# A change to a kernel

A Trainium2 kernel in raw Bass. Each change is traced through the code before it is run; then its result is given, and at the end why.

## The inputs

From the reference program:

~~~python
D_MODEL = 1024
BATCH = 1
SEQ = 1024
DEPTH = 2
CHUNK = 64
Q_BLOCK = 128
F32 = jnp.float32
HEAD_DIM = 64
N_HEADS_SB = 8
N_HEADS_FOX = 8
FORGET_BIAS = 3.0
N_HEADS_DSA = 16
DSA_LATENT = 192
DSA_ROPE = 64
DSA_KEY_DIM = DSA_ROPE + DSA_LATENT
DSA_V_HEAD = 64
IDX_HEADS = 16
IDX_DIM = 64
IDX_TOPK = 256
IDX_SCALE = (IDX_HEADS * IDX_DIM) ** -0.5
ROPE_THETA = 500000.0
D_FF = 2816
CONV_WIDTH = 3
LN_EPS = 1e-5
ALPHA = (2 * DEPTH) ** 0.25
BETA = (8 * DEPTH) ** -0.25
W_IN_AB = 3 * (N_HEADS_SB + N_HEADS_FOX) * HEAD_DIM + N_HEADS_FOX
W_IN_C = N_HEADS_DSA * DSA_KEY_DIM + DSA_ROPE + DSA_LATENT + IDX_HEADS * IDX_DIM + IDX_DIM + IDX_HEADS
kernel_name = 'hybrid_stickbreak_fox_dsa_convffn'
_drawn_inputs = setup_inputs
def setup_inputs(seed: int = 0) -> dict:
    key = jax.random.key(seed)
    ks = jax.random.split(key, 32)
    nrm = lambda k, shape, scale: jax.random.normal(k, shape, F32) * scale
    offsets = jax.random.randint(ks[1], (BATCH, 1), 0, 4096, dtype=jnp.int32)
    positions = (offsets + jnp.arange(SEQ, dtype=jnp.int32)[None, :]).astype(jnp.int32)
    inp = {'x': nrm(ks[0], (BATCH, SEQ, D_MODEL), 1.0), 'positions': positions}
    d_in = D_MODEL ** -0.5
    inp['l0_w_in'] = nrm(ks[2], (D_MODEL, W_IN_AB), d_in)
    inp['l0_b_f'] = FORGET_BIAS + nrm(ks[3], (N_HEADS_FOX,), 0.1)
    inp['l0_w_o'] = nrm(ks[4], (D_MODEL, D_MODEL), d_in * BETA)
    inp['l0_ln1_g'] = 1.0 + nrm(ks[5], (D_MODEL,), 0.02)
    inp['l0_ln1_b'] = nrm(ks[6], (D_MODEL,), 0.02)
    inp['l0_w_up'] = nrm(ks[7], (D_MODEL, 2 * D_FF), d_in)
    inp['l0_conv_w'] = nrm(ks[8], (CONV_WIDTH, D_FF), CONV_WIDTH ** -0.5)
    inp['l0_conv_b'] = nrm(ks[9], (D_FF,), 0.02)
    inp['l0_w_down'] = nrm(ks[10], (D_FF, D_MODEL), D_FF ** -0.5 * BETA)
    inp['l0_ln2_g'] = 1.0 + nrm(ks[11], (D_MODEL,), 0.02)
    inp['l0_ln2_b'] = nrm(ks[12], (D_MODEL,), 0.02)
    inp['l1_w_in'] = nrm(ks[13], (D_MODEL, W_IN_C), d_in)
    inp['l1_w_uv'] = nrm(ks[14], (N_HEADS_DSA, DSA_LATENT, DSA_V_HEAD), DSA_LATENT ** -0.5)
    inp['l1_w_o'] = nrm(ks[15], (N_HEADS_DSA * DSA_V_HEAD, D_MODEL), (N_HEADS_DSA * DSA_V_HEAD) ** -0.5 * BETA)
    inp['l1_ln1_g'] = 1.0 + nrm(ks[16], (D_MODEL,), 0.02)
    inp['l1_ln1_b'] = nrm(ks[17], (D_MODEL,), 0.02)
    inp['l1_w_up'] = nrm(ks[18], (D_MODEL, 2 * D_FF), d_in)
    inp['l1_conv_w'] = nrm(ks[19], (CONV_WIDTH, D_FF), CONV_WIDTH ** -0.5)
    inp['l1_conv_b'] = nrm(ks[20], (D_FF,), 0.02)
    inp['l1_w_down'] = nrm(ks[21], (D_FF, D_MODEL), D_FF ** -0.5 * BETA)
    inp['l1_ln2_g'] = 1.0 + nrm(ks[22], (D_MODEL,), 0.02)
    inp['l1_ln2_b'] = nrm(ks[23], (D_MODEL,), 0.02)
    return inp
def setup_inputs(seed=0):
    import zlib
    import numpy as np
    out = dict(_drawn_inputs(seed))
    spreads = {}
    factors = {'l0_b_f': 64.0,
     'l0_conv_b': 8.0,
     'l0_ln2_g': 2.688,
     'l1_ln1_g': 2.785,
     'l1_ln1_b': 2.782,
     'l1_conv_b': 8.0,
     'l1_ln2_g': 7.971,
     'l1_ln2_b': 8.211}
    for name, (base, spread) in spreads.items():
        noise = np.random.default_rng([zlib.crc32(name.encode()), seed]).standard_normal(out[name].shape)
        drawn = base * np.exp(spread * noise) if base else spread * noise
        out[name] = __import__('jax').numpy.asarray(drawn.astype(out[name].dtype))
    for name, factor in factors.items():
        out[name] = (out[name] * factor).astype(out[name].dtype)
    return out
~~~

## The kernel

This version passes the check below. Parts that the changes do not touch are left out, as marked.

~~~python
import numpy as np
from contextlib import ExitStack
import concourse.bass as bass
from concourse import mybir
F32 = mybir.dt.float32
BF16 = mybir.dt.bfloat16
I32 = mybir.dt.int32
ALU = mybir.AluOpType
ACT = mybir.ActivationFunctionType
AX = mybir.AxisListType
P = 128
D_MODEL = 1024
SEQ = 1024
DEPTH = 2
KT = D_MODEL // P
TB = SEQ // P
HALF = SEQ // 2
CHUNK = 64
HEAD_DIM = 64
N_SB = 8
N_FOX = 8
N_PAIRS = (N_SB + N_FOX) // 2
N_DSA = 16
LATENT = 192
ROPE = 64
# ... lines 26 to 30 left out
SB_SCALE = float(HEAD_DIM) ** -0.5
# ... lines 32 to 43 left out
BLOCKS = LATE_BLOCKS + EARLY_BLOCKS
GROUP = TB // 2
STEPS = 16
# ... lines 47 to 57 left out
def trailing(pair, slot, kind, prev, lag, after_turn=None):
# ... lines 59 to 65 left out
def wait_if(eng, semaphore, value):
    if not isinstance(value, int) or value > 0:
        eng.wait_ge(semaphore, value)
def wait_apart(eng, always, *waits):
    values = [(s, v if isinstance(v, int) else eng.to_reg(v)) for s, v in waits]
    eng.wait_ge(*always)
    for s, v in values:
        wait_if(eng, s, v)
# ... lines 74 to 76 left out
        self.base, self.used_base = dict(uses), dict(used)
        self.order, self.per_iter = [], {s: 0 for s in range(SLOTS)}
        for slot, _ in pieces:
# ... lines 80 to 88 left out
        slot = self.slot(n)
        return self.base[slot] + i * self.per_iter[slot] + self.order[n]
    def used(self, n, i):
        slot = self.slot(n)
        return self.used_base[slot] + i * self.per_iter[slot] + self.order[n]
def program(nc, t_in, out):
    with ExitStack() as ctx:
        start = (nc.sbuf_base + 63) // 64 * 64
        KB = 1024
        limit = nc.sbuf_usable_end - start
        def sb(name, shape, dt, at):
# ... lines 100 to 102 left out
        class Room:
            def __init__(self, at):
                self.at = at
            def __call__(self, name, shape, dt):
                t = sb(name, shape, dt, self.at)
                self.at += (int(np.prod(shape[1:])) * (2 if dt == BF16 else 4) + 31) // 32 * 32
                return t
        layer_sems = []
        def sem(name):
            layer_sems.append(nc.alloc_semaphore(name))
            return layer_sems[-1]
# ... lines 114 to 138 left out
        res_at = wroom.at
        x_res = wroom("x_res", [P, TB, D_MODEL], F32)
        arena = wroom.at
        ps = ctx.enter_context(nc.psum_tensor("ps", [P, 8, 512], F32))
# ... lines 143 to 151 left out
        feed_qkv = Feed(uses, used, lambda n, i: t_in["l0_qkv"][3 * i + n], [(0, 1024), (1, 1024), (2, 1024)],
                        N_PAIRS, counted=False)
# ... lines 154 to 171 left out
        def load_piece(sp, feed, n, i):
            slot, cols = feed.pieces[n]
            sp.wait_ge(w_split[slot], feed.use(n, i))
            sp.dma_start(w_stage[slot][:, 0:cols], feed.dram(n, i)).then_inc(w_loaded[slot], 16)
# ... lines 176 to 187 left out
        def split_piece(pool, feed, n, i):
            slot, cols = feed.pieces[n]
# ... lines 190 to 194 left out
            pool.tensor_tensor(w_lo[slot][:, 0:cols], w_stage[slot][:, 0:cols], w_hi[slot][:, 0:cols],
                               ALU.subtract).then_inc(w_split[slot], 1)
# ... lines 197 to 220 left out
        def row_product(pe, feed, n, bank, act_hi, act_lo, b, k, tiles):
            slot = feed.slot(n)
            rows = slice(b * P, (b + 1) * P)
# ... lines 224 to 238 left out
        def product_part(pe, feed, n, h, ks):
            slot, bank = feed.slot(n), 2 * n
# ... lines 241 to 248 left out
        def run_phases(*phases):
            with nc.Block() as block:
                @block.sync
                def _(sp):
# ... lines 253 to 255 left out
                def _(pool):
# ... lines 257 to 259 left out
                def _(pe):
# ... lines 261 to 263 left out
                def _(act):
# ... lines 265 to 267 left out
                def _(dve):
                    for p in phases:
                        p["vector"](dve)
        room = Room(arena)
        xt_f = room("xt_f", [P, KT, SEQ], F32)
        rope_rows = room("rope_rows", [P, 4], F32)
        wf_f = room("wf_f", [P, KT, 8], F32)
        wf_hi = room("wf_hi", [P, KT, 8], BF16)
        wf_lo = room("wf_lo", [P, KT, 8], BF16)
# ... lines 277 to 289 stand in the diff
        s_const = sem("const_step")
# ... lines 291 to 297 stand in the diff
        pi_b = float(np.floor(rest * 2 ** 17) / 2 ** 17)
        pi_c = float(np.float32(rest - pi_b))
        magic = 1.5 * 2 ** 23
# ... lines 301 to 307 left out
        def start_scalar(act):
# ... lines 309 to 312 left out
            for k in range(KT):
                act.wait_ge(s_xt[k], 16)
                act.activation(xt_hi[:, k, :], xt_f[:, k, :], ACT.Copy).then_inc(s_xh, 1)
# ... lines 316 to 325 left out
        def start_gpsimd(pool):
            steps = 0
            def done(ins):
                nonlocal steps
                steps += 1
                ins.then_inc(s_const, 1)
            done(pool.memset(ident[:, :], 0.0))
# ... lines 333 to 342 stand in the diff
            done(pool.affine_select(out=mask_strict[:, :], in_=mask_strict[:, :], compare_op=ALU.is_gt,
# ... lines 344 to 354 stand in the diff
            pool.tensor_tensor(wf_lo[:, :, :], wf_f[:, :, :], wf_hi[:, :, :], ALU.subtract).then_inc(s_wfl, 1)
            split_piece(pool, feed_qkv, 0, 0)
            split_piece(pool, feed_qkv, 1, 0)
            split_piece(pool, feed_qkv, 2, 0)
        def start_tensor(pe):
            pe.wait_ge(s_wfl, 1)
            for k in range(KT):
                pe.wait_ge(s_xl, k + 1)
                for h in range(2):
                    for m, (w, a) in enumerate(((wf_hi, xt_hi), (wf_hi, xt_lo), (wf_lo, xt_hi))):
                        mm = pe.matmul(ps[0:8, h, :], w[:, k, :], a[:, k, h * HALF:(h + 1) * HALF],
# ... lines 366 to 371 stand in the diff
            rotary_angles(dve, 0)
            gstep = 0
            def gthen(ins):
                nonlocal gstep
                gstep += 1
                ins.then_inc(s_gdve, 1)
                dve.wait_ge(s_gdve, gstep)
            dve.wait_ge(s_gact, 1)
# ... lines 380 to 393 stand in the diff
        prob = [low(f"prob{b}", [P, SEQ], F32) for b in range(2)]
        assert low.at <= arena
        room = Room(arena)
        mix_hi = room("mix_hi", [P, KT, SEQ], BF16)
        mix_lo = room("mix_lo", [P, KT, SEQ], BF16)
# ... lines 399 to 408 stand in the diff
            ("pos_f", "angle", "turns", "rope_c", "rope_s")]
        pt_hi = [room("pt_hi0", [P, TB, 512], BF16), room("pt_hi1", [P, TB // 2, 512], BF16)]
        pt_lo = [room("pt_lo0", [P, TB, 512], BF16), room("pt_lo1", [P, TB // 2, 512], BF16)]
        s_qk = sem("scores_ready")
        s_sfree = sem("score_bank_read")
        s_r, s_ab, s_e, s_ln, s_sc, s_sub = [sem(n) for n in
            ("relu_ready", "abs_ready", "exp_ready", "log1p_ready", "suffix_ready", "exponent_ready")]
        s_mx, s_nm, s_ri = sem("max_ready"), sem("neg_max_ready"), sem("inverse_ready")
        s_ph = sem("prob_hi_written")
# ... lines 418 to 424 stand in the diff
        def proj_half(pe, e, pair, units):
            n, bank = e // 2, proj_bank(e, pair)
            first = isinstance(pair, int) and pair == 0
            for u in units:
# ... lines 429 to 433 left out
                if e < 4:
                    h = e % 2
                    wh, wl = w_hi[n][:, u * P:(u + 1) * P], w_lo[n][:, u * P:(u + 1) * P]
                    for m, (w, a) in enumerate(((wh, xt_hi), (wh, xt_lo), (wl, xt_hi))):
                        mm = pe.matmul(ps[:, bank, :], w, a[:, u, h * HALF:(h + 1) * HALF],
# ... lines 439 to 448 left out
        def proj_slot(pe, slot, pair):
            for e, slots in enumerate(half_slots):
                if slot in slots:
                    at, of = slots.index(slot), len(slots)
                    proj_half(pe, e, pair, range((8 * at + of - 1) // of, (8 * at + 8 + of - 1) // of))
        def proj_ends(slot, pair, project, first):
            if slot == 0 and not first:
                return [(5, pair)]
            return [(e, pair + 1) for e, slots in enumerate(half_slots) if project and slots[-1] + 1 == slot]
        def proj_dst(e, pair):
            if e < 4:
                hi, lo = ((nq_hi, nq_lo), (nk_hi, nk_lo))[e // 2]
                cols = slice(e % 2 * HALF, (e % 2 + 1) * HALF)
                return hi[:, cols], lo[:, cols], ps[:, proj_bank(e, pair), :]
            hv = e - 4
            return (nv_hi[:, 4 * hv:4 * hv + 4, :], nv_lo[:, 4 * hv:4 * hv + 4, :],
                    ps[:, proj_bank(e, pair), :].rearrange("p (b n) -> p b n", b=4))
        def proj_evac_hi(act, e, pair):
# ... lines 467 to 473 stand in the diff
        def proj_evac_lo(dve, e, pair):
            hi, lo, src = proj_dst(e, pair)
            dve.wait_ge(s_pjh, 6 * pair + e + 1)
            dve.tensor_tensor(lo, src, hi, ALU.subtract).then_inc(s_pjl, 1)
        def make_current_qk(dve, hh, pair):
            wait_if(dve, s_qk, STEPS * (pair - 1) + 8 * (hh + 1))
            dve.wait_ge(s_pjl, 6 * pair + 4)
# ... lines 481 to 494 stand in the diff
                return [(at, 0, i + 1)]
            return [(at, 0, 4), (at + 1, 4, i - 3)]
        def group_end(t):
            return t % 8 // 4 if t % 4 == 3 else None
        class Turning:
            def __init__(self, tag, prob, parts, pt_hi, pt_lo, group_done):
                self.prob, self.parts = prob, parts
                self.pt_hi, self.pt_lo, self.group_done = pt_hi, pt_lo, group_done
                self.made = sem(f"{tag}_turned")
                self.hi = sem(f"{tag}_turned_hi")
                self.lo = sem(f"{tag}_turned_lo")
                assert BATCHES % 2 == 0
            def turn(self, pe, pair, t, weights, ready, in_parts):
                pe.wait_ge(weights, ready)
                for n, j0, m in batch_list(t):
                    wait_if(pe, self.lo, BATCHES * pair + n - 1)
                    for j in range(m):
                        dst, cols = ps[:, 5 + n % 2, j * P:(j + 1) * P], slice((j0 + j) * P, (j0 + j + 1) * P)
# ... lines 513 to 518 left out
            def views(self, t, n, j0, m):
                g, qs = t % 8 // 4, query_block(t) % 4 * P
                src = ps[:, 5 + n % 2, 0:m * P].rearrange("p (b n) -> p b n", b=m)
                return self.pt_hi[g][:, j0:j0 + m, qs:qs + P], self.pt_lo[g][:, j0:j0 + m, qs:qs + P], src
            def write_hi(self, act, pair, t):
                for n, j0, m in batch_list(t):
                    hi, _, src = self.views(t, n, j0, m)
# ... lines 526 to 528 left out
                    act.activation(hi, src, ACT.Copy).then_inc(self.hi, 1)
            def write_lo(self, dve, pair, t):
                for n, j0, m in batch_list(t):
                    hi, lo, src = self.views(t, n, j0, m)
                    dve.wait_ge(self.hi, BATCHES * pair + n + 1)
                    dve.tensor_tensor(lo, src, hi, ALU.subtract).then_inc(self.lo, 1)
# ... lines 535 to 537 left out
        parts0 = [[sb(f"prob_{n}{b}", [P, SEQ], BF16, z_at[b] + 2 * KB * a) for a, n in enumerate(("hi", "lo"))]
                  for b in range(4)]
        turning = Turning("att0", prob, parts0, pt_hi, pt_lo, s_pv)
        def slots_of(kind, prev, last):
            return range(STEPS if kind else TURN_LAG[prev] + last)
        def group_in(slot, after_turn, pair, kind, prev):
            k, p, t = trailing(pair, slot, kind, prev, None, after_turn)
            if not k or group_end(t) is None:
                return None
            return p, 2 * (t // 8) + group_end(t)
        def pair_tensor(pe, pair, kind, prev, project):
            for slot in slots_of(kind, prev, 5):
# ... lines 550 to 560 stand in the diff
                        bank = ps[:, 2 * (t % 2) + c // 512, :]
# ... lines 562 to 573 stand in the diff
                    mm.then_inc(s_qk, 1)
                    if project:
                        proj_slot(pe, slot, pair + 1)
                for part, cuts in enumerate((((0, 3), (0, 1)), ((3, TB), (1, TB // 2)))):
                    found = group_in(slot, 2 + part, pair, kind, prev)
                    if not found:
                        continue
                    p, group = found
                    hh, g = group // 2, group % 2
                    if g == 0 and part == 0:
# ... lines 584 to 597 stand in the diff
                    opening_product(pe, slot, 1, feed_o0, mix_hi, mix_lo, (s_ol, 4 * (N_PAIRS - 1)),
                                    (s_sfree, STEPS * N_PAIRS))
                kind_then, p, t = trailing(pair, slot, kind, prev, None, 0)
                if prev is None and kind_then and t == 0:
                    pe.wait_ge(s_pjl, 6)
                if kind_then == "sb":
                    turning.turn(pe, p, t, s_wsb, STEPS * p + t + 1, False)
                elif kind_then == "fox":
# ... lines 606 to 613 stand in the diff
                t, n = slot, (query_block(slot) + 1) * P
                for e, p in proj_ends(slot, pair, project, prev is None) if kind else ():
                    proj_evac_hi(act, e, p)
                turned, p, at = trailing(pair, slot, kind, prev, None, 1)
                if turned:
                    if prev is None and at == 0:
                        act.wait_ge(s_tabst, 64)
                    turning.write_hi(act, p, at)
# ... lines 622 to 630 stand in the diff
                    act.activation(score_z[t % 4][:, 0:n], banks(2 * (t % 2))[:, 0:n], ACT.Copy,
                                   scale=SB_SCALE).then_inc(s_sfree, 1)
                two_back, p2, t2 = trailing(pair, slot, kind, prev, 2)
                n2 = (query_block(t2) + 1) * P
                if two_back == "fox":
                    act.wait_ge(s_ri, STEPS * (p2 - N_SB // 2) + t2 + 1)
                    wait_if(act, turning.made, turning.prob_free(p2, t2))
                    act.activation(parts0[t2 % 4][0][:, 0:n2], prob[t2 % 4][:, 0:n2], ACT.Copy,
                                   scale=row_inv[:, t2 % 4:t2 % 4 + 1]).then_inc(s_ph, 1)
                if kind == "fox":
                    act.wait_ge(s_nm, STEPS * (pair - N_SB // 2) + t + 1)
                    if t < 4 and prev == "sb":
# ... lines 643 to 646 left out
                    act.activation(prob[t % 4][:, 0:n], banks(2 * (t % 2))[:, 0:n], ACT.Exp, scale=SB_SCALE,
# ... lines 648 to 654 left out
                if one_back == "sb":
                    act.wait_ge(s_e, STEPS * p1 + t1 + 1)
                    act.activation(soft, soft, ACT.Ln, bias=1.0).then_inc(s_ln, 1)
                if two_back == "sb":
# ... lines 659 to 661 left out
        def pair_vector(dve, pair, kind, prev, project):
            own = pair - N_SB // 2
            for slot in slots_of(kind, prev, 5):
                t, n = slot, (query_block(slot) + 1) * P
                for e, p in proj_ends(slot, pair, project, prev is None) if kind else ():
                    proj_evac_lo(dve, e, p)
                turned, p, at = trailing(pair, slot, kind, prev, None, 1)
                if turned:
                    turning.write_lo(dve, p, at)
# ... lines 671 to 679 stand in the diff
                    z = score_z[t % 4][:, 0:n]
                    dve.wait_ge(s_sfree, STEPS * pair + t + 1)
                    wait_if(dve, s_sc, STEPS * pair + t - 1)
# ... lines 683 to 686 left out
                if kind == "fox":
                    dve.wait_ge(s_qk, STEPS * pair + t + 1)
# ... lines 689 to 691 left out
                    dve.tensor_scalar(neg_max[:, t % 4:t % 4 + 1], row_max[:, t % 4:t % 4 + 1], -SB_SCALE, None,
                                      ALU.mult).then_inc(s_nm, 1)
                if kind1 == "fox":
# ... lines 695 to 698 left out
                if two_back == "fox":
                    dve.wait_ge(s_ph, STEPS * (p2 - N_SB // 2) + t2 + 1)
                    dve.scalar_tensor_tensor(parts0[t2 % 4][1][:, 0:n2], prob[t2 % 4][:, 0:n2],
                                             row_inv[:, t2 % 4:t2 % 4 + 1], parts0[t2 % 4][0][:, 0:n2],
                                             ALU.mult, ALU.subtract).then_inc(s_wfox, 1)
                if kind1 == "sb":
# ... lines 705 to 707 left out
                    dve.tensor_tensor_scan(prob[t1 % 4][:, back], prob[t1 % 4][:, back], soft_a[t1 % 2][:, back],
                                           0.0, ALU.add, ALU.add).then_inc(s_sc, 1)
# ... lines 710 to 723 left out
        def split_qkv_lo(pool, n, pair):
            pool.wait_ge(w_cast[n], feed_qkv.use(n, pair) + 1)
            pool.tensor_tensor(w_lo[n][:, :], w_stage[n][:, :], w_hi[n][:, :], ALU.subtract).then_inc(w_split[n], 1)
        def pair_gpsimd_sb(pool, pair):
            for t in range(STEPS):
                n = (query_block(t) + 1) * P
                pool.wait_ge(s_sc, STEPS * pair + t + 1)
                pool.tensor_tensor(prob[t % 4][:, 0:n], score_z[t % 4][:, 0:n], prob[t % 4][:, 0:n],
                                   ALU.subtract).then_inc(s_sub, 1)
                if t == 2:
                    split_qkv_hi(pool, 2, pair + 1)
                elif t == 3:
                    split_qkv_lo(pool, 2, pair + 1)
                elif t in (6, 11):
# ... lines 738 to 753 stand in the diff
            each(eng, N_PAIRS - 1, "fox", "fox", False)
            each(eng, N_PAIRS, None, "fox", False)
        def rotary_angles(dve, t):
# ... lines 757 to 765 left out
            then(dve.tensor_scalar(turns[:, :], angle[:, :], inv_2pi, magic, ALU.mult, ALU.add), 3)
            then(dve.tensor_scalar(turns[:, :], turns[:, :], -magic, None, ALU.add), 4)
            for n, c in enumerate((pi_a, pi_b, pi_c)):
                then(dve.scalar_tensor_tensor(angle[:, :], turns[:, :], -c, angle[:, :], ALU.mult, ALU.add), 5 + n)
# ... lines 770 to 776 left out
        def rotary_finish(dve, t):
# ... lines 778 to 780 left out
            dve.tensor_scalar(rope_c[:, :], rope_c[:, :], -2.0, 1.0, ALU.mult, ALU.add).then_inc(s_tab, 1)
            dve.tensor_scalar(rope_s[:, :], rope_s[:, :], rope_rows[:, 2 * t + 1:2 * t + 2], None,
                              ALU.mult).then_inc(s_tab, 1)
        def rotary_store(act, t):
            act.wait_ge(s_tab, 11 * t + 11)
            for c, tab in enumerate((rope_c, rope_s)):
# ... lines 787 to 789 left out
            load_first(sp, feed_o0)
            sp.wait_ge(s_tabst, 64)
        def heads_gpsimd(pool):
# ... lines 793 to 800 stand in the diff
                split_qkv_hi(pool, 2, pair + 1)
                split_qkv_lo(pool, 2, pair + 1)
# ... lines 803 to 813 stand in the diff
        def heads_tensor(pe):
            for e in range(6):
                proj_half(pe, e, 0, range(8))
# ... lines 817 to 822 stand in the diff
            rotary_store(act, 0)
            proj_evac_hi(act, 0, 0)
            proj_evac_hi(act, 1, 0)
            rotary_sines(act, 1)
            act.preload_act_table_set("natural_log_exp_and_others")
# ... lines 828 to 833 stand in the diff
            proj_evac_lo(dve, 0, 0)
            proj_evac_lo(dve, 1, 0)
            rotary_angles(dve, 1)
# ... lines 837 to 848 left out
        def back_and_norm(tag, feed, tiles, act_hi, act_lo, names, free_at, bank_of, next_feed, early, load_x=None,
                          final=None, after=None, started=None):
            room = Room(free_at)
# ... lines 852 to 857 left out
            s_st, s_mv, s_ve, s_sd, s_rs = [sem(f"{tag}_{n}") for n in
# ... lines 859 to 863 left out
            def block_done(eng, g, j):
                n = g * tiles + tiles - 1
                if j < GROUP - 1:
                    eng.wait_ge(s_blk, (GROUP - 1) * g + j + 1)
                else:
                    eng.wait_ge(w_used[feed.slot(n)], feed.used(n, 0) + 1)
            def turn_banks(i):
                if i < GROUP:
                    bank = bank_of[1 if i == 2 else 0]
                    return bank, bank + 1
                return (bank_of[0], bank_of[1]) if i % 2 == 0 else (bank_of[2], bank_of[3])
            def turned_views(i):
                lo_bank, hi_bank = turn_banks(i)
                cols = slice(BLOCKS[i] * P, (BLOCKS[i] + 1) * P)
# ... lines 878 to 880 left out
            def sync_program(sp):
# ... lines 882 to 899 left out
                if final is not None:
# ... lines 901 to 903 left out
                    sp.wait_ge(s_out, 16 * TB)
# ... lines 905 to 908 left out
            def tensor_program(pe):
# ... lines 910 to 976 left out
                pe.wait_ge(s_nl, 2 * TB)
                for n in range(4):
                    unit(n, 0, range(KT))
            def scalar_program(act):
# ... lines 981 to 984 left out
                def highs(i):
                    act.wait_ge(s_nt, i + 1)
                    for hi, _, src in turned_views(i):
                        act.activation(hi, src, ACT.Copy).then_inc(s_nh, 1)
# ... lines 989 to 1004 left out
            def vector_program(dve):
                def accumulate(i):
# ... lines 1007 to 1010 left out
                    dve.scalar_tensor_tensor(x_res[:, b, :], x_res[:, b, :], ALPHA, banks(bank_of[j]), ALU.mult,
                                             ALU.add).then_inc(s_acc, 1)
# ... lines 1013 to 1019 left out
                    dve.tensor_scalar(ln_rstd[:, b:b + 1], ln_mv[:, b, 1:2], LN_EPS, None, ALU.add).then_inc(s_ve, 1)
                def normalize(i):
# ... lines 1022 to 1024 left out
                    dve.scalar_tensor_tensor(x_res[:, b, :], x_res[:, b, :], ln_mv[:, b, 0:1], g_rows[:, :],
                                             ALU.subtract, ALU.mult).then_inc(s_g, 1)
# ... lines 1027 to 1030 left out
                    dve.scalar_tensor_tensor(x_res[:, b, :], x_res[:, b, :], ln_rstd[:, b:b + 1], b_rows[:, :],
                                             ALU.mult, ALU.add).then_inc(s_b, 1)
                def lows(i):
                    for h, (hi, lo, src) in enumerate(turned_views(i)):
                        dve.wait_ge(s_nh, 2 * i + h + 1)
                        dve.tensor_tensor(lo, src, hi, ALU.subtract).then_inc(s_nl, 1)
# ... lines 1037 to 1074 left out
        def feed_forward_up(tag, feed, conv_rows, next_feed):
# ... lines 1076 to 1081 left out
            s_gt, s_cv, s_ge, s_hm, s_hh, s_hl = [sem(f"{tag}_{n}") for n in
# ... lines 1083 to 1099 left out
            def scalar_program(act):
                with act.Fori(0, feed.iters) as i:
                    for a in range(2):
                        act.wait_ge(w_used[2 * a], feed.used(2 * a, i) + 1)
                        act.wait_ge(s_cv, 3 * (2 * i))
                        act.activation(gate[a][:, 2:SEQ + 2], banks(4 * a), ACT.Copy).then_inc(s_gt, 1)
# ... lines 1106 to 1108 left out
                        act.activation(hid_hi[:, 2 * i + a, :], conv[a][:, :], ACT.Copy).then_inc(s_hh, 1)
            def vector_program(dve):
                dve.wait_ge(s_cw, 16)
                dve.wait_ge(s_zero, 2)
                with dve.Fori(0, feed.iters) as i:
                    for a in range(2):
# ... lines 1115 to 1119 left out
                        dve.tensor_scalar(conv[a][:, :], gate[a][:, 0:SEQ], tap(0), tap(3), ALU.mult,
                                          ALU.add).then_inc(s_cv, 1)
                        dve.wait_ge(s_cv, 3 * m + 1)
                        dve.scalar_tensor_tensor(conv[a][:, :], gate[a][:, 1:SEQ + 1], tap(1), conv[a][:, :],
                                                 ALU.mult, ALU.add).then_inc(s_cv, 1)
                        dve.wait_ge(s_cv, 3 * m + 2)
                        dve.scalar_tensor_tensor(conv[a][:, :], gate[a][:, 2:SEQ + 2], tap(2), conv[a][:, :],
                                                 ALU.mult, ALU.add).then_inc(s_cv, 1)
# ... lines 1128 to 1131 left out
                        dve.tensor_tensor(hid_lo[:, m, :], conv[a][:, :], hid_hi[:, m, :],
                                          ALU.subtract).then_inc(s_hl, 1)
# ... lines 1134 to 1169 left out
        room = Room(arena)
# ... lines 1171 to 1197 left out
        def copy_strip(act, bank, kind, wait_prev):
# ... lines 1199 to 1207 left out
        def index_sync(sp):
            for t, tab in ((0, rope_i), (2, rope_q)):
                for c in range(2):
                    rows = P if t == 0 else ROPE
# ... lines 1212 to 1292 left out
        def index_vector(dve):
            for h in range(2):
                other = slice(64, 128) if h == 0 else slice(0, 64)
# ... lines 1296 to 1299 left out
            def rotate(m, kind, rotated, tabs):
                rows = {"idx": P, "lat": ROPE, "plain": 0}[kind]
# ... lines 1302 to 1353 left out
        room = Room(after_score)
# ... lines 1355 to 1468 left out
        room = Room(arena + 8 * KB + 2 * TB * LATENT * 2 + (sum(span) * 2 + 31) // 32 * 32)
# ... lines 1470 to 1500 left out
        def move_parts(eng, pair, t, far):
# ... lines 1502 to 1504 left out
            g, qs = t % 8 // 4, query_block(t) % 4 * P
# ... lines 1506 to 1508 left out
            dst = pt7[g][:, :, j0:j0 + m, qs:qs + P]
# ... lines 1510 to 1518 left out
        def up_views(group, pair):
            hh, g = group // 2, group % 2
            rows, cols = slice(hh * 64, hh * 64 + 64), slice((1 - g) * 512, (1 - g) * 512 + 512)
# ... lines 1522 to 1524 left out
        def latent_tensor(pe, pair, kind, prev):
            for slot in slots_of(kind, prev, 7):
                if kind:
# ... lines 1528 to 1532 left out
                    qs = slice(i * P, (i + 1) * P)
# ... lines 1534 to 1542 left out
                for part, cuts in enumerate((((0, 2), (0, 1)), ((2, 4), (1, 2)), ((4, TB), (2, TB // 2)))):
                    found = group_in(slot, 2 + part, pair, kind, prev)
                    if not found:
                        continue
                    p, group = found
# ... lines 1548 to 1554 left out
                    for ct, parts in enumerate((((val_hi, low_cols, 0), (val_hi, low_cols, 1),
                                                 (val_lo, low_cols, 0)),
                                                ((val_hi, both, 0), (val_hi, high_cols, 1)))):
                        _, _, dst = context_views(ct)
                        if part == 0 and ct == 1:
                            wait_if(pe, s_upl, 4 * p + group)
                        for j in range(*cuts[g]):
                            qs = max(0, j - 4) * P if g == 0 else j * P
                            ends = j == (TB, TB // 2)[g] - 1
# ... lines 1564 to 1575 left out
                found = group_in(slot, 5, pair, kind, prev)
                if found:
                    p, group = found
# ... lines 1579 to 1581 left out
                    _, _, dst = up_views(group, p)
# ... lines 1583 to 1588 left out
        def latent_scalar(act, pair, kind, prev):
            for slot in slots_of(kind, prev, 7):
                turned, p, at = trailing(pair, slot, kind, prev, None, 1)
# ... lines 1592 to 1595 left out
                found = group_in(slot, 6, pair, kind, prev)
# ... lines 1597 to 1717 left out
def tiles(w, cols=P):
# ... lines 1719 to 1723 left out
    rows = np.zeros((P, 4), np.float32)
# ... lines 1725 to 1788 left out
~~~

## The check

Each version is built for the chip and then run in the instruction-level simulator with its race detector on. The run must end, and the outputs must be finite and agree with the reference within bounds. A version can fail by a data race, a semaphore race, a deadlock, NaN or inf, wrong values, a read of memory that it has not written, or a refusal by the build. The simulator fills memory that was never written with NaN and refuses most reads of bytes that still belong to an earlier tile.

## Change 1, to the kernel above

~~~diff
--- before.py
+++ after.py
@@ -277,13 +277,13 @@
         gate_b = room("gate_b", [8, 1], F32)
         low = Room(res_at)
         cum_rows = low("cum_rows", [96, SEQ], BF16)
-        cum_pick = low("cum_pick", [96, N_FOX, P], BF16)
         gate_x = room("gate_x", [8, SEQ], F32)
         gate_a = room("gate_a", [8, SEQ], F32)
         gate_m = room("gate_m", [8, SEQ], F32)
         gate_c = room("gate_c", [8, SEQ], F32)
         gate_p = room("gate_p", [8, SEQ], BF16)
         tables = nc.dram_tensor("rope_tables", (4, P, SEQ), F32, kind="Internal").ap()
+        cum_dram = nc.dram_tensor("cum_rows", (N_FOX, 3, SEQ), BF16, kind="Internal").ap()
         s_pos, s_wf = sem("pos_loaded"), sem("wf_loaded")
         s_xt = [sem(f"xt_loaded{k}") for k in range(KT)]
         s_xh, s_xl = sem("xt_hi_written"), sem("xt_lo_written")
@@ -291,7 +291,7 @@
         s_wfh, s_wfl = sem("wf_hi_written"), sem("wf_lo_written")
         s_tab, s_sin, s_tabst = sem("table_step"), sem("table_sin"), sem("table_stored")
         s_gmm, s_gact, s_gdve = sem("gate_product"), sem("gate_act"), sem("gate_dve")
-        CONST_STEPS, GATE_STEPS = 14, 10
+        CONST_STEPS, GATE_STEPS, QK_COPIES = 9, 10, 6
         inv_2pi = float(np.float32(1 / (2 * np.pi)))
         pi_a = 6.28125
         rest = 2 * np.pi - pi_a
@@ -333,10 +333,8 @@
             done(pool.memset(ident_b[:, :], 0.0))
             done(pool.memset(mask_strict[:, :], 0.0))
             done(pool.memset(mask_causal[:, :], 0.0))
-            done(pool.memset(cum_pick[:, :, :], 0.0))
-            done(pool.memset(cum_rows[:, :], 0.0))
             done(pool.memset(ones[:, :], 1.0))
-            pool.wait_ge(s_const, 7)
+            pool.wait_ge(s_const, 5)
             for m in (ident, ident_b):
                 done(pool.affine_select(out=m[:, :], in_=m[:, :], compare_op=ALU.not_equal, fill=1.0,
                                         base=0, pattern=[[-1, P]], channel_multiplier=1))
@@ -344,11 +342,6 @@
                                     fill=MASKED, base=0, pattern=[[-1, P]], channel_multiplier=1))
             done(pool.affine_select(out=mask_causal[:, :], in_=mask_causal[:, :], compare_op=ALU.is_ge,
                                     fill=MASKED, base=0, pattern=[[-1, P]], channel_multiplier=1))
-            for r in range(3):
-                done(pool.affine_select(out=cum_pick[:, :, :], in_=cum_pick[:, :, :],
-                                        compare_op=ALU.not_equal, fill=-1.0 / SB_SCALE, base=-32 * r,
-                                        pattern=[[-1, N_FOX], [0, P]], channel_multiplier=1))
-                pool.wait_ge(s_const, steps)
             pool.wait_ge(s_wf, 32)
             pool.tensor_copy(wf_hi[:, :, :], wf_f[:, :, :]).then_inc(s_wfh, 1)
             pool.wait_ge(s_wfh, 1)
@@ -366,6 +359,10 @@
                                        start=(k == 0 and m == 0), stop=(k == KT - 1 and m == 2))
             mm.then_inc(s_gmm, 1)
         def start_vector(dve):
+            for hh in range(2):
+                other = slice((1 - hh) * HEAD_DIM, (2 - hh) * HEAD_DIM)
+                dve.memset(q_ext[hh][other, :], -1.0 / SB_SCALE).then_inc(s_half, 1)
+                dve.memset(k_ext[hh][other, :], 0.0).then_inc(s_half, 1)
             for k in range(KT):
                 dve.wait_ge(s_xh, k + 1)
                 dve.tensor_tensor(xt_lo[:, k, :], xt_f[:, k, :], xt_hi[:, k, :], ALU.subtract).then_inc(s_xl, 1)
@@ -380,14 +377,13 @@
             gthen(dve.tensor_scalar(gate_m[:, :], gate_x[:, :], 0.0, None, ALU.min))
             dve.wait_ge(s_gact, 4)
             gthen(dve.tensor_tensor_scan(gate_c[:, :], gate_m[:, :], gate_a[:, :], 0.0, ALU.add, ALU.subtract))
-            dve.wait_ge(s_const, 6)
             for r in range(3):
                 gthen(dve.tensor_copy(gate_p[:, :], gate_c[:, :]))
                 gthen(dve.tensor_copy(cum_rows[32 * r:32 * r + 8, :], gate_p[:, :]))
                 if r < 2:
                     gthen(dve.tensor_tensor(gate_c[:, :], gate_c[:, :], gate_p[:, :], ALU.subtract))
-        low = Room(res_at + 4 * KB)
-        pick_now = low("pick_now", [96, 2, P], BF16)
+        low = Room(res_at + 2 * KB)
+        mix_t, mix_f = low("mix_t", [P, 512], F32), low("mix_f", [P, 512], F32)
         z_at = [low.at, low.at + 4 * KB]
         score_z = [low(f"score_z{b}", [P, SEQ], F32) for b in range(2)]
         soft_a = [low(f"soft_a{b}", [P, SEQ], F32) for b in range(2)]
@@ -399,10 +395,11 @@
         prob += [room(f"prob{b}", [P, SEQ], F32) for b in range(2, 4)]
         z_at += [room.at, room.at + 4 * KB]
         score_z += [room(f"score_z{b}", [P, SEQ], F32) for b in range(2, 4)]
-        q_both, k_twice = [[room(f"{n}{hh}", [P, SEQ], BF16) for hh in range(2)] for n in ("q_both", "k_twice")]
-        k_lo = room("k_lo", [P, SEQ], BF16)
+        q_both, k_twice, q_ext, k_ext = [[room(f"{n}{hh}", [P, SEQ], BF16) for hh in range(2)]
+                                         for n in ("q_both", "k_twice", "q_ext", "k_ext")]
         nq_hi, nq_lo, nk_hi, nk_lo = [room(n, [P, SEQ], BF16) for n in ("nq_hi", "nq_lo", "nk_hi", "nk_lo")]
-        v_hi, v_lo, nv_hi, nv_lo = [room(n, [P, TB, P], BF16) for n in ("v_hi", "v_lo", "nv_hi", "nv_lo")]
+        v_both = [room(f"v_both{hh}", [P, TB, P], BF16) for hh in range(2)]
+        nv_hi, nv_lo = [room(n, [P, TB, P], BF16) for n in ("nv_hi", "nv_lo")]
         scratch = Room(room.at)
         pos_i = scratch("pos_i", [P, SEQ], I32)
         pos_f, angle, turns, rope_c, rope_s = [scratch(n, [P, SEQ], F32) for n in
@@ -418,7 +415,10 @@
         s_wsb, s_wfox = sem("sb_weights_ready"), sem("fox_weights_ready")
         s_pv, s_oh, s_ol = sem("pv_ready"), sem("mix_hi_written"), sem("mix_lo_written")
         s_pj, s_pjh, s_pjl = sem("projected"), sem("proj_hi_written"), sem("proj_lo_written")
-        s_cur, s_curv, s_pick = sem("qk_current"), sem("v_current"), sem("pick_current")
+        s_cur, s_curv = sem("qk_current"), sem("v_current")
+        s_cum, s_cumk = sem("cum_stored"), [sem(f"cum_current{hh}") for hh in range(2)]
+        s_ot, s_os = sem("mix_part_copied"), sem("mix_summed")
+        s_half = sem("halves_set")
         half_slots = [(0, 1), (2, 3, 4), (5, 6, 7), (8, 9), (10, 11, 12), (13, 14, 15)]
         def proj_bank(e, pair):
             return 2 + e if isinstance(pair, int) and pair == 0 else 4
@@ -467,7 +467,7 @@
             hi, _, src = proj_dst(e, pair)
             act.wait_ge(s_pj, 6 * pair + e + 1)
             if e == 0:
-                wait_if(act, s_cur, 10 * pair)
+                wait_if(act, s_cur, 2 * QK_COPIES * pair)
             if e == 4:
                 wait_if(act, s_curv, 4 * pair)
             act.activation(hi, src, ACT.Copy).then_inc(s_pjh, 1)
@@ -481,14 +481,21 @@
             rows = slice(hh * HEAD_DIM, (hh + 1) * HEAD_DIM)
             other = slice((1 - hh) * HEAD_DIM, (2 - hh) * HEAD_DIM)
             for dst, to, src in ((q_both[hh], rows, nq_hi), (q_both[hh], other, nq_lo), (k_twice[hh], rows, nk_hi),
-                                 (k_twice[hh], other, nk_hi), (k_lo, rows, nk_lo)):
+                                 (k_twice[hh], other, nk_hi), (q_ext[hh], rows, nq_hi), (k_ext[hh], rows, nk_lo)):
                 dve.tensor_copy(dst[to, :], src[rows, :]).then_inc(s_cur, 1)
         def make_current_v(dve, hh, pair):
             wait_if(dve, s_pv, 4 * (pair - 1) + 2 * (hh + 1))
             dve.wait_ge(s_pjl, 6 * pair + 6)
             cols = slice(hh * HEAD_DIM, (hh + 1) * HEAD_DIM)
-            for dst, src in ((v_hi, nv_hi), (v_lo, nv_lo)):
-                dve.tensor_copy(dst[:, :, cols], src[:, :, cols]).then_inc(s_curv, 1)
+            other = slice((1 - hh) * HEAD_DIM, (2 - hh) * HEAD_DIM)
+            for to, src in ((cols, nv_hi), (other, nv_lo)):
+                dve.tensor_copy(v_both[hh][:, :, to], src[:, :, cols]).then_inc(s_curv, 1)
+        def load_cum(act, hh, pair):
+            act.wait_ge(s_qk, STEPS * (pair - 1) + 8 * (hh + 1))
+            at = (1 - hh) * HEAD_DIM
+            act.dma_start(k_ext[hh][at:at + 3, :],
+                          cum_dram[bass.ds(2 * (pair - N_SB // 2) + hh, 1)].rearrange("a r s -> (a r) s")
+                          ).then_inc(s_cumk[hh], 16)
         def batch_list(t):
             i, at = query_block(t), batches_through(t) - (2 if query_block(t) >= 4 else 1)
             if i < 4:
@@ -550,11 +557,10 @@
                 if kind:
                     t, i, hh = slot, query_block(slot), slot // 8
                     n = (i + 1) * P
-                    rows = slice(hh * HEAD_DIM, (hh + 1) * HEAD_DIM)
                     if t % 8 == 0:
-                        pe.wait_ge(s_cur, 10 * pair + 5 * (hh + 1))
+                        pe.wait_ge(s_cur, QK_COPIES * (2 * pair + hh + 1))
                         if kind == "fox":
-                            pe.wait_ge(s_pick, 2 * (pair - N_SB // 2) + hh + 1)
+                            pe.wait_ge(s_cumk[hh], 16 * (pair - N_SB // 2 + 1))
                     wait_if(pe, s_sfree, STEPS * pair + t - 1)
                     for c in range(0, n, 512):
                         w = min(512, n - c)
@@ -562,12 +568,9 @@
                         ends = c + w == n
                         qs = slice(i * P, (i + 1) * P)
                         parts = [(q_both[hh][:, qs], k_twice[hh][:, c:c + w]),
-                                 (q_both[hh][rows, qs], k_lo[rows, c:c + w])]
+                                 (q_ext[hh][:, qs], k_ext[hh][:, c:c + w])]
                         for m, (a, b) in enumerate(parts):
-                            mm = pe.matmul(bank[:, 0:w], a, b, start=(m == 0), stop=(m == 1 and kind == "sb" and not ends))
-                        if kind == "fox":
-                            mm = pe.matmul(bank[:, 0:w], pick_now[:, hh, :], cum_rows[:, c:c + w],
-                                           start=False, stop=not ends)
+                            mm = pe.matmul(bank[:, 0:w], a, b, start=(m == 0), stop=(m == 1 and not ends))
                         if ends:
                             mask = mask_strict if kind == "sb" else mask_causal
                             mm = pe.matmul(bank[:, w - P:w], ident_b[:, :], mask[:, :], start=False, stop=True)
@@ -584,14 +587,13 @@
                         pe.wait_ge(s_curv, 4 * p + 2 * (hh + 1))
                     if part == 0:
                         pe.wait_ge(turning.lo, BATCHES * p + batches_through(4 * group + 3))
-                        wait_if(pe, s_ol, 4 * p + group)
+                        wait_if(pe, s_os, 4 * p + group)
                     for j in range(*cuts[g]):
                         qs = max(0, j - 4) * P if g == 0 else j * P
                         ends = j == (TB, TB // 2)[g] - 1
-                        for m, (v, pt) in enumerate(((v_hi, pt_hi), (v_lo, pt_hi), (v_hi, pt_lo))):
-                            mm = pe.matmul(ps[hh * 64:hh * 64 + 64, 7, qs:512], v[:, j, hh * 64:hh * 64 + 64],
-                                           pt[g][:, j, qs:512], start=(j == 0 and m == 0),
-                                           stop=(ends and m == 2), skip_group_check=True)
+                        for m, pt in enumerate((pt_hi, pt_lo)):
+                            mm = pe.matmul(ps[:, 7, qs:512], v_both[hh][:, j, :], pt[g][:, j, qs:512],
+                                           start=(j == 0 and m == 0), stop=(ends and m == 1), skip_group_check=True)
                     if part == 1:
                         mm.then_inc(s_pv, 1)
                 if not kind:
@@ -606,8 +608,9 @@
                     turning.turn(pe, p, t, s_wfox, STEPS * (p - N_SB // 2) + t + 1, True)
         def mix_views(group, pair):
             hh, g = group // 2, group % 2
-            rows, cols = slice(hh * 64, hh * 64 + 64), slice((1 - g) * 512, (1 - g) * 512 + 512)
-            return mix_hi[rows, pair, cols], mix_lo[rows, pair, cols], ps[rows, 7, :]
+            rows, other = slice(hh * 64, hh * 64 + 64), slice((1 - hh) * 64, (2 - hh) * 64)
+            cols = slice((1 - g) * 512, (1 - g) * 512 + 512)
+            return mix_hi[rows, pair, cols], mix_lo[rows, pair, cols], rows, other
         def pair_scalar(act, pair, kind, prev, project):
             own = pair - N_SB // 2
             for slot in slots_of(kind, prev, 5):
@@ -622,9 +625,21 @@
                 found = group_in(slot, 4, pair, kind, prev)
                 if found:
                     p, group = found
-                    hi, _, src = mix_views(group, p)
+                    _, _, rows, other = mix_views(group, p)
                     act.wait_ge(s_pv, 4 * p + group + 1)
-                    act.activation(hi, src, ACT.Copy).then_inc(s_oh, 1)
+                    act.activation(mix_t[rows, :], ps[other, 7, :], ACT.Copy).then_inc(s_ot, 1)
+                found = group_in(slot, 5, pair, kind, prev)
+                if found:
+                    p, group = found
+                    hi, _, rows, _ = mix_views(group, p)
+                    act.wait_ge(s_os, 4 * p + group + 1)
+                    act.activation(hi, mix_f[rows, :], ACT.Copy).then_inc(s_oh, 1)
+                if kind == "fox" and slot == 0:
+                    load_cum(act, 1, pair)
+                if project and slot == 11 and (kind == "fox" or isinstance(pair, int) and pair == N_SB // 2 - 1):
+                    if kind == "sb":
+                        act.wait_ge(s_cum, 48)
+                    load_cum(act, 0, pair + 1)
                 if kind == "sb":
                     act.wait_ge(s_qk, STEPS * pair + t + 1)
                     wait_if(act, s_sub, STEPS * pair + t - 3)
@@ -671,9 +686,15 @@
                 found = group_in(slot, 4, pair, kind, prev)
                 if found:
                     p, group = found
-                    hi, lo, src = mix_views(group, p)
+                    _, _, rows, _ = mix_views(group, p)
+                    dve.wait_ge(s_ot, 4 * p + group + 1)
+                    dve.tensor_tensor(mix_f[rows, :], ps[rows, 7, :], mix_t[rows, :], ALU.add).then_inc(s_os, 1)
+                found = group_in(slot, 5, pair, kind, prev)
+                if found:
+                    p, group = found
+                    hi, lo, rows, _ = mix_views(group, p)
                     dve.wait_ge(s_oh, 4 * p + group + 1)
-                    dve.tensor_tensor(lo, src, hi, ALU.subtract).then_inc(s_ol, 1)
+                    dve.tensor_tensor(lo, mix_f[rows, :], hi, ALU.subtract).then_inc(s_ol, 1)
                 kind1, p1, t1 = trailing(pair, slot, kind, prev, 1)
                 n1 = (query_block(t1) + 1) * P
                 if kind == "sb":
@@ -738,16 +759,12 @@
                     split_qkv_hi(pool, t // 11, pair + 2)
                 elif t in (7, 12):
                     split_qkv_lo(pool, t // 12, pair + 2)
-        def pick_head(pool, pair, hh):
-            if not isinstance(pair, int) or pair > N_SB // 2:
-                pool.wait_ge(s_qk, STEPS * (pair - 1) + 8 * (hh + 1))
-            pool.tensor_copy(pick_now[:, hh:hh + 1, :],
-                             cum_pick[:, bass.ds(2 * (pair - N_SB // 2) + hh, 1), :]).then_inc(s_pick, 1)
         def all_pairs(eng, each):
             first_fox = N_SB // 2
             each(eng, 0, "sb", None, True)
-            with eng.Fori(1, first_fox) as pair:
+            with eng.Fori(1, first_fox - 1) as pair:
                 each(eng, pair, "sb", "sb", True)
+            each(eng, first_fox - 1, "sb", "sb", True)
             each(eng, first_fox, "fox", "sb", True)
             with eng.Fori(first_fox + 1, N_PAIRS - 1) as pair:
                 each(eng, pair, "fox", "fox", True)
@@ -793,8 +810,6 @@
             for n in range(2):
                 split_qkv_hi(pool, n, 1)
                 split_qkv_lo(pool, n, 1)
-            for hh in range(2):
-                pick_head(pool, N_SB // 2, hh)
             with pool.Fori(0, N_SB // 2) as pair:
                 pair_gpsimd_sb(pool, pair)
             with pool.Fori(N_SB // 2, N_PAIRS - 2) as pair:
@@ -803,11 +818,8 @@
                 for n in range(2):
                     split_qkv_hi(pool, n, pair + 2)
                     split_qkv_lo(pool, n, pair + 2)
-                    pick_head(pool, pair + 1, n)
             split_qkv_hi(pool, 2, N_PAIRS - 1)
             split_qkv_lo(pool, 2, N_PAIRS - 1)
-            for hh in range(2):
-                pick_head(pool, N_PAIRS - 1, hh)
             split_first(pool, feed_o0, (3,))
             pool.wait_ge(s_pj, 6 * N_PAIRS)
             split_first(pool, feed_o0, (0, 1, 2))
@@ -817,6 +829,7 @@
             pe.wait_ge(s_gact, 1)
             pe.wait_ge(s_gdve, GATE_STEPS)
             pe.wait_ge(s_const, CONST_STEPS)
+            pe.wait_ge(s_half, 4)
             all_pairs(pe, pair_tensor)
         def heads_scalar(act):
             rotary_sines(act, 0)
@@ -828,6 +841,9 @@
             for e in range(2, 6):
                 proj_evac_hi(act, e, 0)
             rotary_store(act, 1)
+            act.wait_ge(s_gdve, GATE_STEPS)
+            for r in range(3):
+                act.dma_start(cum_dram[:, r, :], cum_rows[32 * r:32 * r + 8, :]).then_inc(s_cum, 16)
             all_pairs(act, pair_scalar)
         def heads_vector(dve):
             rotary_finish(dve, 0)
~~~

### Trace

**Step 1. Hunks in order.**
- 277: drops SBUF `cum_pick`; adds DRAM `cum_dram` (8, 3, SEQ).
- 291: `CONST_STEPS` 14→9, `QK_COPIES` 6.
- 333, 344: Pool loses two memsets and three selects; its wait goes 7→5.
- 366: DVE memsets half of `q_ext[hh]` and `k_ext[hh]`, increments `s_half`.
- 380: drops DVE's `s_const` wait; `pick_now` gives way to `mix_t`, `mix_f`; `z_at` moves.
- 399: `q_ext`, `k_ext`, `v_both` replace `k_lo`, `v_hi`, `v_lo`.
- 418: new semaphores.
- 467, 481: new copies, `s_cur` counts, `load_cum`.
- 550–606: scores use two full products; PV writes all 128 partitions of bank 7 and waits on `s_os`.
- 622, 671: two-stage mix evacuation on ScalarE and VectorE.
- 738: `pick_head` gone; pair 3 peeled.
- 793–828: Pool calls removed; PE waits `s_half`; ScalarE stores `cum_rows`.

**Step 2. Constants.** Memsets now are `ident`, `ident_b`, `mask_strict`, `mask_causal`, `ones`: five, matching `pool.wait_ge(s_const, 5)`. Selects are two identities and two masks, total 9, matching PE's wait. The removed `s_const` 6 wait guarded the zeroing of `cum_rows`, which is gone. Are unzeroed rows of `cum_rows` still read? Its only printed reader is now `cum_rows[32 * r:32 * r + 8, :]`, exactly the rows DVE writes.

**Step 3. Gate count.** `gate_m` is 1, the scan 2, then r=0 adds 3, r=1 adds 3, r=2 adds 2: 10 = `GATE_STEPS`. ScalarE waits for 10 before the three stores, so all three row groups have landed.

**Step 4. Do the early memsets hit start-phase buffers?** From `arena`: `xt_f` 32768, small tensors 576 (32+256+128+128+32), gates 4×4096+2048, ending at 51776. The later room: mix 32768, prob 8192, score_z 8192 gives 49152; four tensors of 2048 put `q_ext0` at 57344. `k_ext1` ends at 65536. No overlap; scratch begins later still. Partitions are 0:64 or 64:128, legal starts.

**Step 5. Low room.** 2K + `mix_t` 2K + `mix_f` 2K = 6K; score_z to 14K, soft_a to 22K, prob to 30K. `x_res` is 32K, so `assert low.at <= arena` holds. The main room grows by 6 KiB; the sizes before `arena` are left out, so its total cannot be formed.

**Step 6. Score algebra.** For hh=0, `q_ext[0][0:64]`=q_hi, `k_ext[0][0:64]`=k_lo; partitions 64:128 hold -8 against 0, except 64:67 holding the three cum parts. The sum is q_hi·k_lo − 8·cum, and scale 0.125 gives −cum. The first part gives q_hi·k_hi + q_lo·k_hi. In sb pairs the added rows are zero. The head row `2 * (pair - N_SB // 2) + hh` matches the removed pick. Stop flags: m=1 stops unless `ends`, where the mask product stops.

**Step 7. `s_cur`.** Six copies per head, 12 per pair. PE at pair 0 waits 6, 12; at pair 3, 42, 48; at pair 7, 90, 96. ScalarE e=0 waits 12·pair. These agree.

**Step 8. `load_cum`.** Does each pair get both loads? hh=0: issued at slot 11 of pairs 3 (int, peeled), 4, 5, 6, for pairs 4–7. hh=1: slot 0 of pairs 4–7. PE waits 16, 32, 48, 64 on each. Before overwriting hh=0 for pair 4, `s_qk` ≥ 16·3+8 = 56: slots 0–7 of pair 3 are complete. For hh=1 it is 64, the whole pair. The Trainium skill's DMA page says separate DMAs through one engine are unordered, so the DRAM store needs a real wait: `act.wait_ge(s_cum, 48)` precedes the first load, and 48 is the full total of three stores. Two loads on one `s_cumk` cannot be in flight together, since the later one waits for scores that waited for the earlier. The memset of the same bytes precedes through `s_half` → PE → `s_qk`.

**Step 9. Can ScalarE's wait at slot 0 deadlock?** It needs PE's slot 15 of the previous pair. That product needs `s_sfree` 16p+14, which counts steps 0–13, already past on ScalarE. Slot 11's wait needs only PE slot 7. No cycle in printed lines.

**Step 10. PV.** `v_both[0]` columns 0:64 are v_hi, 64:128 v_lo. Two products give v_hi·(hi+lo) on `rows`, v_lo·(hi+lo) on `other`; the extra lo·lo term only refines. The first product has qs=0 and clears the whole bank. `make_current_v` waits 4(pair−1)+2(hh+1), after both groups of that head. `s_curv` stays 4 per pair.

**Step 11. Mix chain.** For n = 4p+group: PE `s_pv` n+1 → ScalarE copies `ps[other,7]` → `s_ot` → VectorE adds `ps[rows,7]` → `s_os` → one slot later ScalarE writes hi → `s_oh` → VectorE writes lo → `s_ol`. Bank 7 readers are serialised; PE's next group waits `s_os` n+1. `mix_t` is rewritten only after ScalarE itself waited `s_os`; `mix_f` only after VectorE waited `s_oh`. The PSUM page allows VectorE one PSUM tensor input: the add has one.

**Step 12. Does the tail reach `group_in(slot, 5)`?** `slots_of(kind, prev, 5)` gives slots below `TURN_LAG[prev] + 5`. If the lag is `TURN_LAG` plus `after_turn`, t=15 falls at slot TURN_LAG+5−1, the last one. The body of `trailing` is left out; the printed lines show no missing slot.

**Step 13. Neighbours lost with `pick_head`.** Its `s_qk` waits went with its own copy. The weight splits are also called inside `pair_gpsimd_sb` without it, so they did not rely on it there. Peeling pair 3 gives integer indices as pairs 4 and 7 already do.

**Step 14. Remaining questions.** `x_res` loads over `mix_t`/`mix_f` are guarded by left-out lines. The DRAM name `"cum_rows"` equals the SBUF one; how the builder treats this is not shown. Neither can carry a finding.

**Step 15. Weighing.** No printed line yields a fault. The riskiest new access is the DMA into `k_ext[hh][at:at + 3, :]`, closed by `act.wait_ge(s_qk, STEPS * (pair - 1) + 8 * (hh + 1))` before it and PE's `s_cumk` wait after. Residual risk is in the tail slot count, `x_res` load waits, the name and space. The forecast is a pass.

Verdict before the run: it passes the check (chance of passing: 69 in 100).

### Result

The version failed with a data race.

~~~text
RaceCondition: Single-core race (core 0)
WRITE(mix_f_90) without proper synchronization with prior op READ(mix_f_90) which is DVE instruction #922, but this WRITE is only synchronized with DVE instructions through #921.
Prior Instruction I-10909 : DVE TensorTensor wait:S[mix_hi_written]>=31 out=[dt.bfloat16@mix_lo_98_set+531968:[[8192, 64], [1, 512]]] in=[dt.float32@mix_f_90_set+32768:[[512, 64], [1, 512]], dt.bfloat16@mix_hi_97_set+531968:[[8192, 64], [1, 512]]] op=AluOpType.subtract  update:S[mix_lo_written]++1
Current Instruction I-10911 : DVE TensorTensor wait:S[mix_part_copied]>=32 out=[dt.float32@mix_f_90_set+32768:[[512, 64], [1, 512]]] in=[dt.float32@ps_set+265728:[[4096, 64], [1, 512]], dt.float32@mix_t_89_set+32768:[[512, 64], [1, 512]]] op=AluOpType.add  update:S[mix_summed]++1
~~~

## Trying a fix

Both instructions are VectorE's, on `mix_f` partitions 64:128. The prior one waits for `mix_hi_written` 31: the subtract that reads `mix_f` for n = 4p+group = 30. The current one waits for `mix_part_copied` 32: the add that overwrites it for n = 31. VectorE's wait on `s_oh` precedes that subtract's read, so it cannot show that the read ended; step 11 took it as if it could. Queue order is not completion. The original PE wait `s_ol` >= n, followed by `s_pv`, would have carried completion into this add through ScalarE. The change made it `wait_if(pe, s_os, 4 * p + group)`, which covers only add 30. A repair must order add n after subtract n-1, whose increment makes `s_ol` n. Waiting on VectorE supplies this and keeps the early release of bank 7. `mix_t` is already covered by ScalarE's `s_os` wait.

~~~diff
--- before.py
+++ after.py
@@ -688,4 +688,5 @@
                     p, group = found
                     _, _, rows, _ = mix_views(group, p)
+                    wait_if(dve, s_ol, 4 * p + group)
                     dve.wait_ge(s_ot, 4 * p + group + 1)
                     dve.tensor_tensor(mix_f[rows, :], ps[rows, 7, :], mix_t[rows, :], ALU.add).then_inc(s_os, 1)
~~~

Before add n, VectorE now waits until n subtracts have completed, so no read of `mix_f` remains outstanding. Subtract n-1 stands earlier in VectorE's queue and needs only the already produced `s_os` and `s_oh`, so the wait should not deadlock; n = 0 skips it. No count or space changes. The race appeared at the last group, so later code may hide another fault, chiefly the left-out guards of `x_res` loads over `mix_t` and `mix_f`. A pass is likelier than not. Chance of passing: 79 in 100.

The patched version passed the check.

The run confirms that ordering the add after the earlier subtract removes the reported race and that no fault hidden behind it stops the check; the patched version was not run on a chip. The wait is a real cure. Putting `s_ol` back in PE's wait would also serve, at the cost of the early release of bank 7; that was not run.

## Why change 1 failed

The deciding rule, from the message, is that issue order on VectorE does not order a read before a later write of the same bytes: the write needs a wait that follows the read's completion, or an explicit drain of VectorE between the two. Before the change there was no `mix_f`; the subtract read bank 7, and PE's wait on `s_ol` guarded its reuse. Chip harm is unclear: the Trainium skill's VectorE page measures stale read-after-write, but only draws the last input consumed before the next op.

The trace in hindsight. Step 11 went wrong: "`mix_f` only after VectorE waited `s_oh`." The step listed the chain up to `s_ol` and never asked who waits on `s_ol` before the next add.

The printed diff answers it: the PE line that waited on `s_ol` now waits on `s_os`, which the add signals before the subtract. Following the last two groups into the drain would have shown the subtract as VectorE's last printed instruction before the next add, with no later signal in the printed lines to cover it.

Step 15 therefore wrongly said that no printed line yields a fault, and ranked the wrong access as riskiest. Steps 4, 5, 7 and 8 recount correctly.

To carry over. When an evacuation is split through a single staging buffer, list every reader of that buffer, including those on the writing engine, and find what orders each reader's completion before the next write: a wait on its own semaphore, a wait on a later instruction that completes after it, for a compute reader on the writing engine an explicit drain of that engine between the two, or any of these carried by a signal through other engines. Trace it in the drain too, where no later instruction supplies the order by accident.
